# A change to a kernel

A Trainium2 kernel in Tile. Each change is traced through the code before it is run; then its result is given, and at the end why.

## The inputs

From the reference program:

~~~python
D_MODEL = 1024
BATCH = 1
SEQ = 256
DEPTH = 1
MIX_WIDTH = D_MODEL
HEAD_DIM = 64
SWA_Q_HEADS = 8
SWA_KV_HEADS = 2
SWA_GROUP = SWA_Q_HEADS // SWA_KV_HEADS
WINDOW = 128
BLOCK = 128
DIFF_HEADS = 4
DIFF_VDIM = 2 * HEAD_DIM
Q_BLOCK = 128
SWA_Q_COLS = SWA_Q_HEADS * HEAD_DIM
SWA_KV_COLS = SWA_KV_HEADS * HEAD_DIM
DIFF_QK_COLS = DIFF_HEADS * 2 * HEAD_DIM
DIFF_V_COLS = DIFF_HEADS * DIFF_VDIM
IN_COLS = SWA_Q_COLS + 2 * SWA_KV_COLS + 2 * DIFF_QK_COLS + DIFF_V_COLS
SWA_OUT = SWA_Q_HEADS * HEAD_DIM
DIFF_OUT = DIFF_HEADS * DIFF_VDIM
MEM_LEN = 256
CROSS_HEADS = 4
CROSS_HEAD_DIM = D_MODEL // CROSS_HEADS
D_FF = 4 * D_MODEL
ROPE_THETA = 10000.0
NORM_EPS = 1e-5
DEPTH_2 = 2
D_FF_2 = 2816
N_EVEN = (DEPTH_2 + 1) // 2
N_ODD = DEPTH_2 // 2
N_ADA = 9
EPS = 1e-6
NEG_INF = -1e30
CONV_WIDTH = 512
CONV_GROUPS = 8
CONV_TAPS = 3
MLA_HEADS = 8
MLA_NOPE = 64
MLA_ROPE = 32
MLA_V = 64
Q_LORA = 256
KV_LORA = 128
HY_IN = 3 * CONV_WIDTH + Q_LORA + KV_LORA + MLA_ROPE
def setup_inputs(seed=0):
    out = dict(first_inputs(seed))
    for name, value in second_inputs(seed + 1).items():
        if name != "x":
            out[name + "_2"] = value
    return out
def setup_inputs(seed=0):
    import zlib
    import numpy as np
    out = dict(_drawn_inputs(seed))
    spreads = {}
    factors = {'g_mix': 3.006,
     'sinks': 7.919,
     'lambda_q1': 3.711,
     'lambda_k2': 8.0,
     'g_diff': 4.324,
     'g_cross': 8.0,
     'g_mem': 8.0,
     'g_mlp': 3.185,
     'g_final': 2.747,
     'norm_g_2': 5.022,
     'final_g_2': 8.43,
     'hy_q_norm_2': 60.353,
     'hy_kv_norm_2': 64.0,
     'nsa_cmp_pe_2': 57.976,
     'nsa_gate_b_2': 64.0,
     'nsa_cmp_w1_2': 3.115}
    for name, (base, spread) in spreads.items():
        noise = np.random.default_rng([zlib.crc32(name.encode()), seed]).standard_normal(out[name].shape)
        drawn = base * np.exp(spread * noise) if base else spread * noise
        out[name] = __import__('jax').numpy.asarray(drawn.astype(out[name].dtype))
    for name, factor in factors.items():
        out[name] = (out[name] * factor).astype(out[name].dtype)
    return out
~~~

## The kernel

This version passes the check below. Parts that the changes do not touch are left out, as marked.

~~~python
import math
from collections import deque
from contextlib import ExitStack
import numpy as np
import concourse.bass as bass
import concourse.tile as tile
from concourse import mybir
import concourse._compat as _compat
def _warn_once_fixed(msg, *args, **kwargs):
    pass
_compat.warn_once_per_call_stack = _warn_once_fixed
_compat.log.warn_once_per_call_stack = _warn_once_fixed
F = mybir.dt.float32
R = mybir.dt.float32r
B16 = mybir.dt.bfloat16
I32 = mybir.dt.int32
AF = mybir.ActivationFunctionType
OP = mybir.AluOpType
AX = mybir.AxisListType
P = 128
S = 256
D = 1024
KD = D // P
# ... lines 24 to 28 left out
SPLIT_AHEAD = 3
LEAD = 2
def _tiles(w):
    K, M = w.shape
    return w.reshape(K // P, P, M // P, P).transpose(0, 2, 1, 3)
def _units(seq):
    T, _, n = seq.shape
# ... lines 36 to 39 left out
def pack_pairs(w):
    t = _tiles(w)
    K, M = t.shape[:2]
# ... lines 43 to 47 left out
def pack_rows(w, kk):
    K, M = w.shape
# ... lines 50 to 58 left out
def layout(i):
# ... lines 60 to 96 left out
    uq = g("hy_w_uq_2")[0].reshape(256, 8, 96)
    uq = np.concatenate([uq, np.zeros((256, 8, 32), np.float32)], 2).reshape(256, 8 * P)
    a["hy_uq"] = pack_pairs(uq)
    ukv = g("hy_w_ukv_2")[0].reshape(P, 8, P)
# ... lines 101 to 131 left out
def constants():
# ... lines 133 to 154 left out
    inv = np.zeros((P, 2), np.float32)
    inv[:, 0] = f64[p % 32]
    inv[64:96, 1] = f16[(r - 64) % 16]
    sgn = np.zeros((P, 2), np.float32)
    sgn[:, 0] = np.where(p % 64 < 32, -1.0, 1.0)
    sgn[64:96, 1] = np.where(r - 64 < 16, -1.0, 1.0)
    parts = [eye, perm64, permM, kz,
             np.where(ok, 0.0, NEG).reshape(P, 32), ok.reshape(P, 32), inv, sgn]
    join = lambda xs: np.ascontiguousarray(np.concatenate([x.astype(np.float32) for x in xs], 1))
    return join(parts), join([caus, prev, caus, vz.reshape(P, 512)])
class Slices:
    def __init__(self, sizes):
        self.at, o = {}, 0
        for n, s in sizes:
            self.at[n] = (o, o + s)
            o += s
        self.size = o
COLP = Slices([("c", 8), ("g_mix", 8), ("g_cross", 8), ("g_mem", 8), ("g_mlp", 8), ("g_final", 8),
               ("final_g", 8), ("norm_g", 48), ("ada_b", 144), ("conv", 12), ("q_norm", 2),
               ("kv_norm", 1), ("g_diff", 1), ("pe", 32), ("w2k", 128), ("w2v", 128)])
ROWP = Slices([("sinks", 8), ("lq1", 64), ("lk1", 64), ("lq2", 64), ("lk2", 64), ("gate_b", 48)])
# ... lines 176 to 183 stand in the diff
        if j >= len(b) or (i < len(a) and i * len(b) <= j * len(a)):
            out.append(a[i])
            i += 1
        else:
            out.append(b[j])
            j += 1
    return out
class Kernel:
    def __init__(self, tc, ctx, dram, out):
        self.tc, self.nc, self.dram, self.out = tc, tc.nc, dram, out
        pool = lambda n, b, **k: ctx.enter_context(tc.tile_pool(name=n, bufs=b, **k))
        self.const = pool("const", 1)
        self.work = pool("work", 2)
        self.gp = pool("gp", 64)
# ... lines 198 to 204 stand in the diff
        return self.work.tile(shape, dt, name=name, tag=tag or name, bufs=bufs)
    def t(self, name, shape=None, dt=F):
        return self.work.tile(shape or [P, S], dt, name=name, tag="t", bufs=9)
    def c(self, name, shape, dt=F):
# ... lines 209 to 214 stand in the diff
        self.flip ^= 1
        if self.flip:
# ... lines 217 to 219 left out
    def split(self, hi, lo, src):
        self.act(hi, src)
        self.nc.vector.tensor_tensor(lo, src, hi.bitcast(F), OP.subtract)
    def mm(self, out, lhsT, rhs, start=True, stop=True):
# ... lines 224 to 231 left out
    def stream_init(self, steps):
        entries, seen, nreg = [], None, 0
        for s in steps:
# ... lines 235 to 238 left out
            if s.sub is not None:
                entries[-1][3].append(s.sub)
        self.order = sorted(range(len(entries)), key=lambda e: entries[e][0])
        self.entries = entries
        self.live, self.raws, self.next_dma = 0, {}, 0
        self.subs = [(e, n, len(x[3])) for e, x in enumerate(entries) for n in range(len(x[3]))]
        self.next_split = 0
        self.parts = {}
    def issue(self, upto=RAW_BUFS):
        while self.live < upto and self.next_dma < len(self.order):
            e = self.order[self.next_dma]
            name, idx = self.entries[e][1]
            src = self.dram[name]
            n = src.shape[-1]
            t = self.rawp.tile([P, 2048], F, name="raw", tag="raw")
            self.nc.sync.dma_start(t[:, :n], src[idx])
# ... lines 255 to 262 stand in the diff
                assert self.next_split > must
                break
            a, b = self.entries[e][3][n]
            hi = self.hp.tile([P, 1024], R, name="whi", tag="whi")
            lo = self.hp.tile([P, 1024], R, name="wlo", tag="wlo")
            self.split(hi[:, :b - a], lo[:, :b - a], self.raws[e][:, a:b])
            self.parts[self.next_split] = (hi, lo)
# ... lines 270 to 272 left out
            self.next_split += 1
# ... lines 274 to 293 left out
    def pairs(self, name, x, kc, evac, unit0=0, npairs=None):
        steps, state = [], {}
        sub_tiles = 8
        total = npairs * kc * 2
        for s0 in range(0, total, sub_tiles):
            def fn(hi, lo, s0=s0):
                for t in range(s0, s0 + sub_tiles):
                    pr, r = divmod(t, 2 * kc)
                    k, m = divmod(r, 2)
                    if r == 0:
                        state["ps"] = self.ps("mm", [P, 2, S], "mm")
                    o = (t - s0) * P
                    xh, xl = x[0](k), x[1](k)
                    self.mm3(state["ps"][:, m, :], (hi[:, o:o + P], lo[:, o:o + P]), (xh, xl),
                             start=r == 0, stop=k == kc - 1)
                    if r == 2 * kc - 1:
                        evac(pr, state["ps"])
            u, o = divmod(s0 * P, 2048)
            steps.append(Step(fn, (name, unit0 + u), (o, o + 1024)))
        return steps
    def singles(self, name, x, kc, evac, nm=8):
        steps, state = [], {}
        for s0 in range(0, nm * kc, 8):
            def fn(hi, lo, s0=s0):
                for t in range(s0, s0 + 8):
                    m, k = divmod(t, kc)
                    if k == 0:
                        state["ps"] = self.ps("mm", [P, S], "mm")
                    o = (t - s0) * P
                    self.mm3(state["ps"], (hi[:, o:o + P], lo[:, o:o + P]), (x[0](k), x[1](k)),
                             start=k == 0, stop=k == kc - 1)
                    if k == kc - 1:
                        evac(m, state["ps"])
# ... lines 327 to 329 left out
    def rowsteps(self, name, x, width, evac, unit0=0, nk=8, kk=4, sub_k=2):
        steps, state = [], {}
        for k0 in range(0, nk, sub_k):
            def fn(hi, lo, k0=k0):
                if k0 == 0:
                    state["ps"] = [self.ps("mm", [P, 512], "mm") for _ in range(2)]
                for k in range(k0, k0 + sub_k):
                    o = (k - k0) * width
                    for tb in range(2):
                        t = slice(tb * P, tb * P + P)
                        self.mm3(state["ps"][tb][:, :width], (hi[:, o:o + width], lo[:, o:o + width]),
                                 (x[0](k)[:, t], x[1](k)[:, t]), start=k == 0, stop=k == nk - 1, swap=True)
                if k0 + sub_k == nk:
                    for tb in range(2):
                        evac(tb, state["ps"][tb])
# ... lines 345 to 347 left out
    def norm_part(self, st, c, n, xc, gain):
# ... lines 349 to 371 left out
    def norm_sum(self, st, width, eps):
        nc = self.nc
        two = "two" in st
        ps = self.ps("ssum", [P, 4], "O", bufs=1)
# ... lines 376 to 388 left out
        def diag(rr):
            dg = self.t("dg")
            for tb in range(2):
                nc.vector.tensor_scalar(dg[:, tb * P:tb * P + P], self.eye, rr[:, tb:tb + 1], None, op0=OP.mult)
            return dg
        rr = inverse(ps[:, 0:2], eps, "rr")
        if two:
            v = self.w("v2", [P, 2])
            nc.vector.tensor_mul(v, rr, rr)
            nc.vector.tensor_tensor(v, ps[:, 2:4], v, OP.mult)
# ... lines 399 to 403 left out
            st["dg"] = diag(rr)
    def norm_bc(self, st):
# ... lines 406 to 415 stand in the diff
                                               op0=OP.mult, op1=OP.mult)
            else:
                nc.vector.tensor_tensor(t, st["xg"][c], st["rb"], OP.mult)
# ... lines 419 to 435 stand in the diff
            steps.append(Step(part))
        steps += self.take(fill[0])
        steps.append(Step(lambda: self.norm_sum(st, width, eps)))
        steps += self.take(fill[1])
        def f2():
            self.norm_bc(st)
            self.norm_apply(st, n, shift, dst)
            if table is not None:
                self.nc.scalar.preload_act_table(table)
            if after is not None:
# ... lines 446 to 448 left out
        steps += self.take(fill[2])
        return steps
    def h_alloc(self):
        hi = self.work.tile([P, KD, S], R, name="hhi", tag="hhi", bufs=1)
        lo = self.work.tile([P, KD, S], R, name="hlo", tag="hlo", bufs=1)
        self.h = (hi, lo)
    def h_dst(self):
        def dst(c):
            if c == 0:
                self.h_alloc()
            return self.h[0][:, c, :], self.h[1][:, c, :]
        return dst
    def h_src(self):
        return (lambda k: self.h[0][:, k, :], lambda k: self.h[1][:, k, :])
    def take(self, n):
        out = []
        while self.fill and (n > 0 or self.fill[0].unit is None):
            s = self.fill.popleft()
            out.append(s)
            if s.unit is not None:
                n -= 1
        return out
    def take_all(self, r):
        out = []
        while self.fill and self.fill[0].tag <= r:
            out.append(self.fill.popleft())
        return out
    def ada_steps(self, l):
        st = {}
        steps = []
        M = self.M[l]
        def unit(u):
            def fn(raw):
                if u == 0:
                    st["ps"] = self.ps("ada", [P, 512], "ada", bufs=1)
                for b in range(4):
                    if u < 32:
                        r, k, w = u // 8, u % 8, 512
                        self.mm(st["ps"][32 * b:32 * b + 32, :], self.Z[:, k, 31 - r:63 - r],
                                raw[:, b * 512:(b + 1) * 512], start=u == 0, stop=u == 31)
                        continue
                    for kk in range(2):
                        k = 2 * (u - 32) + kk
# ... lines 492 to 502 stand in the diff
                if r == 4:
                    for g in range(4):
# ... lines 505 to 514 left out
                for s in (2 * r, 2 * r + 1):
                    if s in (1, 4, 7):
                        self.nc.vector.scalar_tensor_tensor(
                            M[:, s, :], M[:, s, :], 1.0, self.norm_g[:, l, s // 3, :],
                            op0=OP.add, op1=OP.mult)
                    elif s in (2, 8):
                        self.nc.vector.tensor_scalar(M[:, s, :], M[:, s, :], 0.5, None, op0=OP.mult)
            return fn
        for u in range(36):
            s = Step(unit(u), (f"ada{l}", u), raw=True)
# ... lines 525 to 534 stand in the diff
        if mask == "caus":
            self.mm(ps[:, 0:3:2, :], self.identb, self.mask[:, 0:3:2, :], start=True, stop=False)
        else:
            self.mm(ps, self.identb, self.mask, start=True, stop=False)
        self.mm(ps[:, 0, :], q[:, :P], kz[:, :P], start=False, stop=True)
        self.mm(ps[:, 1:3, :], q[:, P:], kz, start=False, stop=True)
        return ps
    def softmax(self, ps, sink=None, factor=None):
        nc = self.nc
        nm = self.w("nm", [P, 2], bufs=4)
# ... lines 545 to 547 left out
        if sink is not None:
# ... lines 549 to 559 left out
        if factor is not None:
            nc.vector.tensor_tensor(r, r, factor, OP.mult)
        return p, r
    def scale_p(self, p, r):
        nc = self.nc
        nc.vector.tensor_scalar(p[:, 0, :], p[:, 0, :], r[:, 0:1], None, op0=OP.mult)
        nc.vector.tensor_scalar(p[:, 1:3, :], p[:, 1:3, :], r[:, 1:2], None, op0=OP.mult)
    def transp(self, p):
        ps = self.ps("pT", [P, 3, P], "T")
        for s in range(3):
            self.nc.tensor.transpose(ps[:, s, :], p[:, s, :], self.eye)
        t = self.w("pTs", [P, 3 * P], bufs=3)
        self.copy(t, ps.rearrange("p a b -> p (a b)"))
        return t
    def pv(self, o, v0, v1, pT, start=True, stop=True):
        self.mm(o, v0, pT[:, :S], start=start, stop=False)
        self.mm(o[:, P:], v1, pT[:, S:], start=False, stop=stop)
    def rope(self, ps, C, Sn, perm, scale):
        raw = self.t("ra")
        self.act(raw, ps)
        def fin(outs):
            nc = self.nc
            rot = self.ps("rot", [P, S], "S")
            self.mm(rot, perm, raw)
            t1 = self.t("rt1")
            nc.vector.scalar_tensor_tensor(t1, raw, scale, C, op0=OP.mult, op1=OP.mult)
            t2 = self.t("rt2")
            nc.vector.scalar_tensor_tensor(t2, rot, scale, Sn, op0=OP.mult, op1=OP.mult)
            for rows, dst in outs:
                nc.vector.tensor_add(dst[rows], t1[rows], t2[rows])
        return fin
    def split_out(self, ps, name, scale=None):
        hi, lo = self.g(name + "h", R), self.g(name + "l", R)
        if scale is None:
            self.split(hi, lo, ps)
# ... lines 595 to 603 left out
    def load_consts(self):
# ... lines 605 to 616 left out
        k = lambda n: cst[:, CST.at[n][0]:CST.at[n][1]]
        self.eye, self.perm64, self.permM = k("eye"), k("perm64"), k("permM")
        self.kzm, self.cadd, self.cmul = k("kz"), k("cadd"), k("cmul")
        self.inv, self.sgn = k("inv"), k("sgn")
# ... lines 621 to 628 left out
            nc.vector.memset(t, e)
            self.eps[e] = t
    def late_loads(self):
        nc = self.nc
        rowp = self.c("rowp", [P, ROWP.size])
        self.posi = self.w("posi", [P, 2, S], I32, tag="big", bufs=1)
        nc.sync.dma_start(self.posi, self.dram["pos"])
        nc.sync.dma_start(rowp, self.dram["rowp"])
        self.row = lambda n: rowp[:, ROWP.at[n][0]:ROWP.at[n][1]]
        self.issue(2)
        self.mtmp = []
        for n, e in ((0, 384), (384, 640), (640, 896)):
            t = self.w("mtmp", [P, 384], tag="p", bufs=4)
            nc.sync.dma_start(t[:, :e - n], self.dram["cstb"][:, n:e])
            self.mtmp.append((t, n, e))
        self.issue(4)
        self.mem = [self.g(f"mem{c}") for c in range(KD)]
        for c in range(KD):
            nc.sync.dma_start(self.mem[c], self.dram["memT"][:, c, :])
        self.issue()
    def late_consts(self):
# ... lines 650 to 652 left out
        for t, n, e in self.mtmp:
            nc.gpsimd.tensor_copy(mvf[:, n:e], t[:, :e - n])
# ... lines 655 to 689 stand in the diff
        self.sinks = self.row("sinks")
        self.nsinks = self.c("nsinks", [P, 8])
        nc.vector.tensor_scalar(self.nsinks, self.sinks, -1.0, None, op0=OP.mult)
        d = self.w("lam", [P, 2], bufs=1)
        for n in range(2):
            t = self.w("lamt", [P, 64], bufs=1)
            nc.vector.tensor_mul(t, self.row(f"lq{n + 1}"), self.row(f"lk{n + 1}"))
            nc.vector.tensor_reduce(d[:, n:n + 1], t, AX.X, OP.add)
        self.act(d, d, AF.Exp)
        self.lam = self.c("lamc", [P, 1])
        nc.vector.tensor_sub(self.lam, d[:, 0:1], d[:, 1:2])
        nc.vector.tensor_scalar(self.lam, self.lam, 0.8 - 0.6, None, op0=OP.add)
    def first_block(self):
        nc = self.nc
        steps = [Step(self.load_consts)]
        st = {}
        xs = lambda c: self.x[:, c, :]
        gcol = lambda n: (lambda c: self.col(n)[:, c:c + 1])
# ... lines 708 to 726 stand in the diff
        C = lambda: self.tab[0]
# ... lines 728 to 737 left out
        def fin_in(pr):
            def fn():
# ... lines 740 to 750 left out
                for m in range(2):
# ... lines 752 to 757 left out
                    else:
                        hd = 2 * (pr - 5) + m
                        for n in range(2):
# ... lines 761 to 767 stand in the diff
            for n in range(2):
                self.copy(vd[tb][n], ps[:, n * S:(n + 1) * S])
# ... lines 770 to 780 stand in the diff
            def fn():
                j, kv = hd % 4, hd // 4
                ps = self.scores(qr[j], kz[kv], mask="swa")
                p, r = self.softmax(ps, sink=hd)
                self.scale_p(p, r)
                sw[hd] = p
            return Step(fn)
        def sT(hd):
            def fn():
                sw[hd] = self.transp(sw[hd])
            return Step(fn)
# ... lines 792 to 798 stand in the diff
                    o[j] = self.split_out(sw["o"], "o")
            return Step(fn)
        heads = [(j, kv) for j in range(4) for kv in range(2)]
        att = []
        for n in range(8 + 4):
            if n < 8:
                att.append(sS(heads[n][0] + 4 * heads[n][1]))
            if 2 <= n < 10:
                att.append(sT(heads[n - 2][0] + 4 * heads[n - 2][1]))
# ... lines 808 to 817 stand in the diff
            def fn():
                ab = []
                for n in range(2):
                    ps = self.scores(qd[hd], kd[hd, n])
                    ab.append(self.softmax(ps, factor=None if n == 0 else self.lam.to_broadcast([P, 2])))
                (p0, r0), (p1, r1) = ab
                self.scale_p(p1, r1)
                nc.vector.scalar_tensor_tensor(p0[:, 0, :], p0[:, 0, :], r0[:, 0:1], p1[:, 0, :],
                                               op0=OP.mult, op1=OP.subtract)
                nc.vector.scalar_tensor_tensor(p0[:, 1:3, :], p0[:, 1:3, :], r0[:, 1:2], p1[:, 1:3, :],
                                               op0=OP.mult, op1=OP.subtract)
                df[hd] = p0
            return Step(fn)
        def dT(hd):
            def fn():
                df[hd] = self.transp(df[hd])
# ... lines 834 to 852 left out
        def dR():
# ... lines 854 to 862 left out
        def dO(hd):
            def fn():
                tp = self.ps("odT", [P, 2, P], "T")
                od = dall["o"][hd]
                for tb in range(2):
                    nc.tensor.transpose(tp[:, tb, :], od[:, tb * P:tb * P + P], self.eye)
                o[4 + hd] = self.split_out(tp.rearrange("p a b -> p (a b)"), "o", scale=self.gd)
            return Step(fn)
        def gd():
            self.gd = self.c("gd", [P, 1])
            nc.vector.tensor_scalar(self.gd, self.col("g_diff"), 0.8, None, op0=OP.mult)
        datt = [Step(gd)]
        for n in range(4 + 2):
            if n < 4:
                datt.append(dS(n))
            if 1 <= n < 5:
# ... lines 879 to 885 stand in the diff
                ck[2 * pr + m] = self.g("ck")
                self.copy(ck[2 * pr + m], ps[:, m, :])
        def evac_cv(half):
            def fn(tb, ps):
                for n in range(2):
                    t = cv[tb, 2 * half + n] = self.g("cv")
                    self.copy(t, ps[:, n * S:(n + 1) * S])
            return fn
# ... lines 894 to 900 stand in the diff
                if gate is None:
                    nc.vector.tensor_add(xc, ps, xc)
                else:
                    nc.vector.scalar_tensor_tensor(xc, ps, gate(m), xc, op0=OP.mult, op1=OP.add)
                self.norm_part(st, m, KD, xc, gain)
            return evac
# ... lines 907 to 913 stand in the diff
                t = cq[2 * pr + m] = self.g("cq")
                self.act(t, ps[:, m, :], AF.Copy, scale=1.0 / 16)
        cqs = self.pairs("w_cq", h, KD, evac_cq, npairs=4)
        xa = {}
        def xS(hd, tb):
            def fn():
                ps = self.ps("sc", [P, S], "S")
                for n in range(2):
                    self.mm(ps, cq[2 * hd + n][:, tb * P:tb * P + P], ck[2 * hd + n], start=n == 0, stop=n == 1)
                nm = self.w("nm", [P, 2], bufs=4)
                nc.vector.tensor_reduce(nm[:, 0:1], ps, AX.X, OP.max, negate=True)
                p = self.w("p", [P, 3, P], bufs=4).rearrange("p a b -> p (a b)")
                sm = self.w("sm", [P, 2], bufs=4)
                self.act(p[:, :S], ps, AF.Exp, bias=nm[:, 0:1], accum_out=sm[:, 0:1])
                r = self.w("r", [P, 2], bufs=4)
                nc.vector.reciprocal(r[:, 0:1], sm[:, 0:1])
                nc.vector.tensor_scalar(p[:, :S], p[:, :S], r[:, 0:1], None, op0=OP.mult)
                xa[hd, tb] = p
            return Step(fn)
        def xT(hd):
            def fn():
                tp = self.ps("pT", [P, 2, S], "T")
                for tb in range(2):
                    p = xa.pop((hd, tb))
                    for n in range(2):
                        nc.tensor.transpose(tp[:, n, tb * P:tb * P + P], p[:, n * P:(n + 1) * P], self.eye)
                xa[hd] = [self.g("xpT"), self.g("xpT")]
                for n in range(2):
                    self.copy(xa[hd][n], tp[:, n, :])
            return Step(fn)
        def xP(hd):
# ... lines 945 to 951 stand in the diff
            return Step(fn)
        xatt = []
        for n in range(4 + 2):
            if n < 4:
                xatt += [xS(n, 0), xS(n, 1)]
            if 1 <= n < 5:
                xatt += [xT(n - 1)]
            if 2 <= n:
# ... lines 960 to 968 stand in the diff
                t = self.t("ft")
# ... lines 970 to 976 left out
        mlp = self.pairs("w_up", h, KD, evac_up, npairs=16)
        M = self.M[0]
        def two():
            st["two"] = gcol("g_final")
# ... lines 981 to 988 stand in the diff
        def keep_x():
            rb = self.ps("rb1", [P, S], "S")
            self.mm(rb, self.ones, st["dg1"])
            for c in range(KD):
                nc.vector.scalar_tensor_tensor(xs(c), xs(c), self.col("g_final")[:, c:c + 1], rb,
# ... lines 994 to 1000 stand in the diff
        xs = lambda c: self.x[:, c, :]
        first = (l, f) == (0, 0)
        steps = self.norm_steps(st, KD, D, 1e-5 if first else 1e-6, lambda c: M[:, s0, c:c + 1], self.h_dst(),
                                fill=fill, table=AF.Silu, after=self.keep_x if first else None)
        nxt = {(0, 0): lambda c: self.M[0][:, 4, c:c + 1], (0, 1): lambda c: self.M[1][:, 1, c:c + 1],
               (1, 0): lambda c: self.M[1][:, 4, c:c + 1], (1, 1): lambda c: self.col("final_g")[:, c:c + 1]}[l, f]
        gg = self.gg
        def evac(pr, ps):
            s = self.t("ft")
            self.act(s, ps[:, 0, :], AF.Silu)
            nc.vector.tensor_mul(s, ps[:, 1, :], s)
# ... lines 1012 to 1018 stand in the diff
        st, nc = self.st, self.nc
        M = self.M[0]
        xs = lambda c: self.x[:, c, :]
        steps = self.norm_steps(st, KD, D, 1e-6, lambda c: M[:, 3, c:c + 1], self.h_dst(), fill=(1, 1, 2),
                                table=AF.Exp)
        h = self.h_src()
# ... lines 1025 to 1027 left out
        tab = lambda: self.tab[1]
        def evac_z(pr, ps):
            for m in range(2):
# ... lines 1031 to 1041 left out
                else:
# ... lines 1043 to 1050 left out
                    else:
# ... lines 1052 to 1055 left out
                        for j in (1, 2):
                            nc.vector.scalar_tensor_tensor(a, vp[:, j:j + S], cw(j), a, op0=OP.mult, op1=OP.add)
                        nc.vector.tensor_mul(a, src, a)
                        hi, lo = self.g("yh", R), self.g("yl", R)
                        self.split(hi, lo, a)
                        y[c] = (hi, lo)
        zs = self.pairs("hy_in", h, KD, evac_z, npairs=8)
        def kr_fin():
# ... lines 1064 to 1068 left out
        def kdst(c):
            ckvn[c] = (self.g("ckh", R), self.g("ckl", R))
# ... lines 1071 to 1078 stand in the diff
                pend[2 * pr + m] = self.rope(ps[:, m, :], *tab(), self.permM, scale)
        def fin_q(pr):
            def fn():
# ... lines 1082 to 1088 stand in the diff
                self.act(t[0:64], ps[0:64, m, :])
                nc.vector.tensor_copy(t[64:P], z["kr"][64:P])
        qsrc = (lambda k: cqn[k][0], lambda k: cqn[k][1])
        ksrc = (lambda k: ckvn[k][0], lambda k: ckvn[k][1])
        ukv = self.pairs("hy_ukv", ksrc, 1, evac_k, npairs=4)
        def fn_v(hi, lo):
            for tb in range(2):
                ps = self.ps("mm", [P, 512], "mm")
                t = slice(tb * P, tb * P + P)
                self.mm3(ps, (hi[:, :512], lo[:, :512]), (ksrc[0](0)[:, t], ksrc[1](0)[:, t]), True, True, swap=True)
                v[tb] = [self.g("v"), self.g("v")]
                for n in range(2):
# ... lines 1101 to 1107 stand in the diff
                ps = self.scores(q[hd], kz[hd])
                p, r = self.softmax(ps)
                self.scale_p(p, r)
                sw[hd] = p
            return Step(fn)
        def mT(hd):
            def fn():
                sw[hd] = self.transp(sw[hd])
            return Step(fn)
        def mP(hd):
# ... lines 1118 to 1124 stand in the diff
                    y[4 + hd // 2] = self.split_out(sw["o"], "o")
            return Step(fn)
        for n in range(8 + 4):
            if n < 8:
                at.append(mS(n))
            if 2 <= n < 10:
# ... lines 1131 to 1137 stand in the diff
    def uq_steps(self, qsrc, evac_q, fin_q):
        ss = self.pairs("hy_uq", qsrc, 2, evac_q, npairs=4)
        out = []
        for n, s in enumerate(ss):
# ... lines 1142 to 1144 left out
    def nsa(self):
        st, nc = self.st, self.nc
        M = self.M[1]
        xs = lambda c: self.x[:, c, :]
        steps = self.norm_steps(st, KD, D, 1e-6, lambda c: M[:, 3, c:c + 1], self.h_dst(), fill=(1, 1, 2),
                                table=AF.Silu)
        h = self.h_src()
# ... lines 1152 to 1172 left out
        ins = self.pairs("nsa_in", h, KD, evac_in, npairs=6)
# ... lines 1174 to 1185 left out
        vs = self.rowsteps("nsa_v", h, 304, evac_v)
        def cmp1(m):
# ... lines 1188 to 1203 left out
        def cmp2(m):
# ... lines 1205 to 1262 left out
            def fn():
                s = cmp.pop(("p", half))
                tp = self.ps("cT", [P, 2, P], "T")
                for tb in range(2):
                    nc.tensor.transpose(tp[:, tb, :], s[:, tb].rearrange("p j n -> p (j n)"), self.eye)
                t = cmp["pT", half] = self.g("cpT")
                self.copy(t, tp.rearrange("p a b -> p (a b)"))
            return Step(fn)
        sw = {}
        def nS(j, g, b):
            def fn():
                ps = self.scores(q[j], kz[b, g])
                gv = gate["g"].rearrange("p t (h b) -> p t h b", b=3)
                p, r = self.softmax(ps, factor=gv[:, :, 8 * g + j, 1 + b])
                self.scale_p(p, r)
                sw[j, g, b] = p
            return Step(fn)
        def nT(j, g, b):
            def fn():
                sw[j, g, b] = self.transp(sw[j, g, b])
            return Step(fn)
# ... lines 1284 to 1290 stand in the diff
                if g == 1 and b == 1:
                    o[j] = self.split_out(sw["o"], "o")
            return Step(fn)
        items = [(j, g, b) for j in range(8) for b in range(2) for g in range(2)]
        att = []
        for n in range(len(items) + 4):
            if n == len(items) // 2:
                half = len(att)
            if n < len(items):
                att.append(nS(*items[n]))
            if 2 <= n < len(items) + 2:
                att.append(nT(*items[n - 2]))
            if n in (1, 17):
                att.append(cS(n // 17))
            if n in (3, 19):
# ... lines 1306 to 1314 stand in the diff
        return steps
    def finish(self):
        st, nc = self.st, self.nc
        steps = [Step(lambda: self.norm_sum(st, D, 1e-6))]
        def fn():
            self.norm_bc(st)
            for c in range(0, KD, 2):
                for n in (c, c + 1):
                    nc.vector.tensor_tensor(self.x[:, n, :], st["xg"][n], st["rb"], OP.mult)
                nc.sync.dma_start(self.out[:, c:c + 2, :], self.x[:, c:c + 2, :])
        steps.append(Step(fn))
        return steps
    def build(self):
        self.M = [LazyM(self, 0), LazyM(self, 1)]
        self.fill = deque()
        for l in range(2):
            self.fill.extend(self.ada_steps(l))
# ... lines 1332 to 1339 stand in the diff
        steps += self.finish()
        self.run(postpone(steps))
def postpone(steps):
    out, held = [], []
    for s in steps:
        if s.late:
            held.append([s.late, s])
            continue
        out.append(s)
        for h in held:
            h[0] -= 1.0 if s.sub is not None else 0.0 if s.raw else 0.34
        out += [h[1] for h in held if h[0] <= 0]
        held = [h for h in held if h[0] > 0]
    return out + [h[1] for h in held]
class LazyM:
    def __init__(self, k, l):
        self.k, self.l, self.have = k, l, set()
# ... lines 1357 to 1364 left out
def kernel(**inputs):
# ... lines 1366 to 1369 left out
    dram = {}
    for n, a in arrays.items():
        dram[n] = nc.dram_tensor(n, a.shape, mybir.dt.from_np(a.dtype), kind="ExternalInput").ap()
# ... lines 1373 to 1378 left out
~~~

## The check

Each version is built for the chip and then run in the instruction-level simulator with its race detector on. The run must end, and the outputs must be finite and agree with the reference within bounds. A version can fail by a data race, a semaphore race, a deadlock, NaN or inf, wrong values, a read of memory that it has not written, or a refusal by the build. The simulator fills memory that was never written with NaN and refuses most reads of bytes that still belong to an earlier tile. Tile gives a tile its slot at its first write; tiles of one tag take their slots in the order in which the code first writes them, while other ready work may be reordered; a deadlock over slots is found when the kernel is built.

## Change 1, to the kernel above

~~~diff
--- before.py
+++ after.py
@@ -176,8 +176,8 @@
 CST = Slices([("eye", 128), ("perm64", 128), ("permM", 128), ("kz", 32),
               ("cadd", 32), ("cmul", 32), ("inv", 2), ("sgn", 2)])
 class Step:
-    def __init__(self, fn, unit=None, sub=None, raw=False):
-        self.fn, self.unit, self.sub, self.raw, self.late = fn, unit, sub, raw, 0
+    def __init__(self, fn, unit=None, sub=None, raw=False, late=0):
+        self.fn, self.unit, self.sub, self.raw, self.late = fn, unit, sub, raw, late
 def merge(a, b):
     out, i, j = [], 0, 0
     while i < len(a) or j < len(b):
@@ -198,7 +198,7 @@
         self.rawp = pool("rawp", RAW_BUFS)
         self.hp = pool("hp", SPLIT_BUFS)
         self.psum = pool("psum", 2, space=bass.MemoryType.PSUM)
-        self.flip = 0
+        self.flip = self.oflip = 0
     def g(self, name, dt=F, shape=None):
         return self.gp.tile(shape or [P, S], dt, name=name, tag="g")
     def w(self, name, shape, dt=F, tag=None, bufs=2):
@@ -209,6 +209,11 @@
         return self.const.tile(shape, dt, name=name, tag=name)
     def ps(self, name, shape, tag, bufs=2, dt=F):
         return self.psum.tile(shape, dt, name=name, tag=tag, bufs=bufs)
+    def otile(self, other=False):
+        self.oflip ^= 1
+        if other and self.oflip:
+            return self.ps("o", [P, S], "mm")
+        return self.ps("o", [P, S], "O", bufs=1)
     def act(self, out, in_, func=AF.Copy, **k):
         return self.nc.scalar.activation(out, in_, func, **k)
     def copy(self, out, in_):
@@ -255,8 +260,8 @@
             self.raws[e] = t
             self.next_dma += 1
             self.live += 1
-    def pump(self, must):
-        while self.next_split <= must + SPLIT_AHEAD and self.next_split < len(self.subs):
+    def pump(self, must, ahead=SPLIT_AHEAD):
+        while self.next_split <= must + ahead and self.next_split < len(self.subs):
             e, n, cnt = self.subs[self.next_split]
             self.issue()
             if e not in self.raws:
@@ -406,10 +411,10 @@
         rb = self.ps("rb", [P, S], "S")
         self.mm(rb, self.ones, st["dg"])
         st["rb"] = rb
-    def norm_apply(self, st, n, shift, dst):
+    def norm_apply(self, st, n, shift, dst, c0=0, c1=None):
         nc = self.nc
-        lo_of = []
-        for c in range(n):
+        last = None
+        for c in range(c0, c1 or n):
             t = self.t("nt")
             if "two" in st:
                 nc.vector.scalar_tensor_tensor(t, self.x[:, c, :], st["gain"](c), st["rb"],
@@ -419,17 +424,16 @@
             hi, lo = dst(c)
             if shift is None:
                 self.act(hi, t)
-                lo_of.append((nc.vector.tensor_tensor, (lo, t, hi.bitcast(F), OP.subtract), {}))
+                nxt = (nc.vector.tensor_tensor, (lo, t, hi.bitcast(F), OP.subtract), {})
             else:
                 sh = shift(c)
                 self.act(hi, t, AF.Identity, bias=sh)
-                lo_of.append((nc.vector.scalar_tensor_tensor, (lo, t, sh, hi.bitcast(F)),
-                              dict(op0=OP.add, op1=OP.subtract)))
-            if c:
-                f, a, k = lo_of[c - 1]
-                f(*a, **k)
-        f, a, k = lo_of[-1]
-        f(*a, **k)
+                nxt = (nc.vector.scalar_tensor_tensor, (lo, t, sh, hi.bitcast(F)),
+                       dict(op0=OP.add, op1=OP.subtract))
+            if last:
+                last[0](*last[1], **last[2])
+            last = nxt
+        last[0](*last[1], **last[2])
     def norm_steps(self, st, n, width, eps, shift, dst, fill=(1, 1, 1), part=None, table=None, after=None):
         steps = []
         if part:
@@ -492,11 +496,15 @@
                         self.mm(st["ps"][32 * b:32 * b + 32, :256], self.Z[:, k, 27:59],
                                 raw[:, kk * 1024 + b * 256:kk * 1024 + (b + 1) * 256], start=False, stop=u == 35)
             return fn
+        def keep(r):
+            def fn():
+                st["sb"] = self.w("adasb", [P, 512], tag="big", bufs=1)
+                self.act(st["sb"], st["ps"])
+            return fn
         def post(r):
             def fn():
                 M.have.update((2 * r, 2 * r + 1))
-                sb = self.w("adasb", [P, 512], tag="big", bufs=1)
-                self.act(sb, st["ps"])
+                sb = st["sb"]
                 tp = self.ps("adat", [P, 4, P], "T")
                 for c in range(4):
                     self.nc.tensor.transpose(tp[:, c, :], sb[:, c * P:(c + 1) * P], self.eye)
@@ -525,10 +533,11 @@
             s.tag = 10 * l + min(u // 8, 4)
             steps.append(s)
             if u % 8 == 7 or u == 35:
-                s = Step(post(min(u // 8, 4)))
-                s.tag = 10 * l + min(u // 8, 4)
-                s.late = 2
-                steps.append(s)
+                r = min(u // 8, 4)
+                for f, late in ((keep, 0.9), (post, 2.5)):
+                    s = Step(f(r), late=late)
+                    s.tag = 10 * l + r
+                    steps.append(s)
         return steps
     def scores(self, q, kz, tag="S", mask="caus"):
         ps = self.ps("sc", [P, 3, P], tag)
@@ -655,35 +664,37 @@
         self.mask, self.vzm = mv[:, 0:3, :], mv[:, 3:7, :]
         self.identb = self.c("identb", [P, P], B16)
         nc.gpsimd.tensor_copy(self.identb, self.eye)
-    def rope_tables(self):
+    def rope_tables(self, n):
         nc = self.nc
-        self.tab = []
         two_pi = 2 * math.pi
         c1 = 6.28125
         c2 = float(np.float32(np.round((two_pi - c1) * 2 ** 20) / 2 ** 20))
         c3 = float(np.float32(two_pi - c1 - c2))
         magic = 1.5 * 2 ** 23
         pi = float(np.nextafter(np.float32(math.pi), np.float32(0)))
-        hpi = self.c("hpi", [P, 1])
-        nc.vector.memset(hpi, math.pi / 2)
-        for n in range(2):
-            pos = self.t("posf")
-            nc.vector.tensor_copy(pos, self.posi[:, n, :])
-            ang = self.t("rt1")
-            nc.vector.tensor_scalar(ang, pos, self.inv[:, n:n + 1], None, op0=OP.mult)
-            kf = self.t("rt2")
-            nc.vector.tensor_scalar(kf, ang, 1.0 / two_pi, magic, op0=OP.mult, op1=OP.add)
-            nc.vector.tensor_scalar(kf, kf, magic, None, op0=OP.subtract)
-            for cc in (c1, c2, c3):
-                nc.vector.scalar_tensor_tensor(ang, kf, -cc, ang, op0=OP.mult, op1=OP.add)
-            nc.vector.tensor_scalar(ang, ang, pi, -pi, op0=OP.min, op1=OP.max)
-            sn = self.c(f"sin{n}", [P, S])
-            cs = self.c(f"cos{n}", [P, S])
-            self.act(sn, ang, AF.Sin)
-            self.act(kf, ang, AF.Abs)
-            self.act(cs, kf, AF.Sin, scale=-1.0, bias=hpi)
-            nc.vector.tensor_scalar(sn, sn, self.sgn[:, n:n + 1], None, op0=OP.mult)
-            self.tab.append((cs, sn))
+        if n == 0:
+            self.tab = []
+            self.hpi = self.c("hpi", [P, 1])
+            nc.vector.memset(self.hpi, math.pi / 2)
+        pos = self.t("posf")
+        nc.vector.tensor_copy(pos, self.posi[:, n, :])
+        ang = self.t("rt1")
+        nc.vector.tensor_scalar(ang, pos, self.inv[:, n:n + 1], None, op0=OP.mult)
+        kf = self.t("rt2")
+        nc.vector.tensor_scalar(kf, ang, 1.0 / two_pi, magic, op0=OP.mult, op1=OP.add)
+        nc.vector.tensor_scalar(kf, kf, magic, None, op0=OP.subtract)
+        for cc in (c1, c2, c3):
+            nc.vector.scalar_tensor_tensor(ang, kf, -cc, ang, op0=OP.mult, op1=OP.add)
+        nc.vector.tensor_scalar(ang, ang, pi, -pi, op0=OP.min, op1=OP.max)
+        sn = self.c(f"sin{n}", [P, S])
+        cs = self.c(f"cos{n}", [P, S])
+        self.act(sn, ang, AF.Sin)
+        self.act(kf, ang, AF.Abs)
+        self.act(cs, kf, AF.Sin, scale=-1.0, bias=self.hpi)
+        nc.vector.tensor_scalar(sn, sn, self.sgn[:, n:n + 1], None, op0=OP.mult)
+        self.tab.append((cs, sn))
+        if n:
+            return
         self.Z = self.c("Z", [P, 8, 63])
         nc.gpsimd.memset(self.Z, 0.0)
         self.act(self.Z[:, :, 31], self.col("c"), AF.Silu)
@@ -708,19 +719,22 @@
         def first_part():
             for c in range(KD):
                 self.norm_part(st, c, KD, xs(c), gcol("g_mix"))
+            self.pump(0, 0)
         steps += self.norm_steps(st, KD, D, 1e-5, None, self.h_dst(), fill=(0, 0, 0), part=first_part)
-        steps.append(Step(self.late_consts))
-        steps.append(Step(self.rope_tables))
         h = self.h_src()
         hm = {}
         def mdst(c):
             hm[c] = (self.g(f"hmh{c}", R), self.g(f"hml{c}", R))
             return hm[c]
         stm = {}
-        def mem_part():
-            for c in range(KD):
-                self.norm_part(stm, c, KD, self.mem[c], gcol("g_mem"))
-        msteps = self.norm_steps(stm, KD, D, 1e-5, None, mdst, fill=(0, 0, 0), part=mem_part, table=AF.Exp)
+        mparts = [Step(lambda c=c: self.norm_part(stm, c, KD, self.mem[c], gcol("g_mem"))) for c in range(KD)]
+        msum = Step(lambda: self.norm_sum(stm, D, 1e-5))
+        def mapply(c0):
+            def fn():
+                if c0 == 0:
+                    self.norm_bc(stm)
+                self.norm_apply(stm, KD, None, mdst, c0, c0 + 4)
+            return Step(fn)
         hms = (lambda k: hm[k][0], lambda k: hm[k][1])
         qr, kz, va, qd, kd, vd = {}, {}, {}, {}, {}, {}
         pend = {}
@@ -761,7 +775,7 @@
                             kd[hd, n] = self.zeroed("kd", n)
                         outs = [(slice(0, 64), kd[hd, 0]), (slice(64, P), kd[hd, 1])]
                     pend.pop((pr, m))(outs)
-            return Step(fn)
+            return Step(fn, late=1.3)
         ins = self.pairs("w_in", h, KD, evac_in, npairs=7)
         def evac_v(tb, ps):
             vd[tb] = [self.g("vd"), self.g("vd")]
@@ -770,11 +784,9 @@
         vsteps = self.rowsteps("w_in_v", h, 512, evac_v)
         seq = []
         for pr in range(7):
-            seq += ins[2 * pr:2 * pr + 1]
-            if pr:
-                seq.append(fin_in(pr - 1))
-            seq += ins[2 * pr + 1:2 * pr + 2]
-        seq += vsteps[:1] + [fin_in(6)] + vsteps[1:]
+            seq += ins[2 * pr:2 * pr + 2] + [fin_in(pr)]
+        seq += vsteps
+        seq[1:1] = [Step(lambda: self.rope_tables(0)), Step(self.late_consts)]
         o = {}
         sw = {}
         def sS(hd):
@@ -792,7 +804,7 @@
         def sP(hd, j, kv):
             def fn():
                 if kv == 0:
-                    sw["o"] = self.ps("o", [P, S], "O", bufs=1)
+                    sw["o"] = self.otile()
                 v = lambda tb: va[0][:, tb * P + 64 * kv:tb * P + 64 * kv + 64]
                 self.pv(sw["o"][64 * kv:64 * kv + 64, :], v(0), v(1), sw.pop(hd))
                 if kv == 1:
@@ -808,10 +820,12 @@
             if 4 <= n:
                 j, kv = heads[n - 4]
                 att.append(sP(j + 4 * kv, j, kv))
-        cut = 3 * 3
-        steps += seq[:cut]
-        steps += msteps
-        steps += merge(seq[cut:], att)
+        subs = [n for n, x in enumerate(seq) if x.sub is not None]
+        c1, c2, c3 = subs[4], subs[8], subs[10]
+        steps += seq[:c1] + merge(seq[c1:c2], mparts)
+        steps += seq[c2:c2 + 1] + [msum] + seq[c2 + 1:c3 + 1] + [mapply(0), mapply(4)]
+        steps += [Step(lambda: self.nc.scalar.preload_act_table(AF.Exp))]
+        steps += merge(seq[c3 + 1:], att)
         df = {}
         dall = {}
         def dS(hd):
@@ -879,7 +893,7 @@
                 datt.append(dT(n - 1))
             if 2 <= n:
                 datt.append(dP(n - 2))
-        datt += [Step(dR)] + [dO(n) for n in range(4)]
+        dend = [Step(dR)] + [dO(n) for n in range(4)]
         ck, cv = {}, {}
         def evac_ck(pr, ps):
             for m in range(2):
@@ -894,7 +908,7 @@
         csteps = self.pairs("w_ck", hms, KD, evac_ck, npairs=4)
         for half in range(2):
             csteps += self.rowsteps("w_cv", hms, 512, evac_cv(half), unit0=2 * half)
-        steps += merge(csteps, datt)
+        steps += merge(merge(csteps[:12], datt), self.take(6)) + merge(csteps[12:], dend)
         def residual(st, gate, gain):
             def evac(m, ps):
                 xc = self.x[:, m, :]
@@ -907,7 +921,7 @@
         self.residual = residual
         osrc = (lambda k: o[k][0], lambda k: o[k][1])
         steps += self.singles("w_out", osrc, KD, residual(st, None, gcol("g_cross")))
-        steps += self.norm_steps(st, KD, D, 1e-5, None, self.h_dst(), fill=(1, 1, 2), table=AF.Exp)
+        steps += self.norm_steps(st, KD, D, 1e-5, None, self.h_dst(), fill=(1, 1, 1), table=AF.Exp)
         cq = {}
         def evac_cq(pr, ps):
             for m in range(2):
@@ -945,7 +959,7 @@
             def fn():
                 t = xa.pop(hd)
                 for dc in range(2):
-                    ps = self.ps("o", [P, S], "O", bufs=1)
+                    ps = self.otile(True)
                     for n in range(2):
                         self.mm(ps, cv[n, hd][:, dc * P:dc * P + P], t[n], start=n == 0, stop=n == 1)
                     o[2 * hd + dc] = self.split_out(ps, "o")
@@ -960,9 +974,9 @@
                 xatt += [xP(n - 2)]
         steps += cqs[:4]
         steps += merge(cqs[4:], xatt[:2])
-        steps += merge(xatt[2:], self.take(8))
+        steps += merge(xatt[2:], self.take(4))
         steps += self.singles("w_co", osrc, KD, residual(st, None, gcol("g_mlp")))
-        steps += self.norm_steps(st, KD, D, 1e-5, None, self.h_dst(), fill=(1, 1, 2))
+        steps += self.norm_steps(st, KD, D, 1e-5, None, self.h_dst(), fill=(1, 1, 1))
         gg = {}
         def evac_up(pr, ps):
             for m in range(2):
@@ -981,8 +995,7 @@
             g2 = self.c("g2", [P, KD])
             nc.vector.tensor_mul(g2, self.col("g_final"), M[:, 1, :])
             st["gain"] = lambda c: g2[:, c:c + 1]
-        rest = self.take_all(4)
-        steps += merge(mlp, rest)
+        steps += merge(mlp, self.take(8) + [Step(lambda: self.rope_tables(1))])
         steps.append(Step(two))
         steps += self.singles("w_down", gsrc, 32, residual(st, None, None))
         self.st = st
@@ -994,7 +1007,7 @@
                                                op0=OP.mult, op1=OP.mult)
         self.keep_x = keep_x
         return steps
-    def ff(self, l, f, fill):
+    def ff(self, l, f, fill, spread=0):
         st, nc = self.st, self.nc
         M = self.M[l]
         s0 = 0 if f == 0 else 6
@@ -1012,7 +1025,7 @@
             gh, gl = self.g("gh", R), self.g("gl", R)
             self.split(gh, gl, s)
             gg[pr] = (gh, gl)
-        steps += self.pairs(f"w13_{l}{f}", self.h_src(), KD, evac, npairs=22)
+        steps += merge(self.pairs(f"w13_{l}{f}", self.h_src(), KD, evac, npairs=22), self.take(spread))
         steps += self.singles(f"w2_{l}{f}", self.gsrc, 22, self.residual(st, lambda m: M[:, s0 + 2, m:m + 1], nxt))
         return steps
     def hybrid(self):
@@ -1071,8 +1084,7 @@
             return ckvn[c]
         nq = self.norm_steps(stq, 2, 256, 1e-6, None, qdst, fill=(0, 0, 0))
         nk = self.norm_steps(stk, 1, 128, 1e-6, None, kdst, fill=(0, 0, 0), table=AF.Exp)
-        steps += zs[:4]
-        steps += zs[4:5] + [nq[0], nk[0], Step(kr_fin)] + zs[5:6] + [nq[1], nk[1]] + self.take(2)
+        steps += zs[:5] + [nq[0], nk[0]] + zs[5:7] + [nq[1], nk[1], Step(kr_fin)]
         scale = 96 ** -0.5
         def evac_q(pr, ps):
             for m in range(2):
@@ -1082,7 +1094,7 @@
                 for m in range(2):
                     t = q[2 * pr + m] = self.g("q")
                     pend.pop(2 * pr + m)([(slice(0, P), t)])
-            return Step(fn)
+            return Step(fn, late=0.9)
         def evac_k(pr, ps):
             for m in range(2):
                 t = kz[2 * pr + m] = self.g("k")
@@ -1101,7 +1113,7 @@
                     self.copy(v[tb][n], ps[:, n * S:(n + 1) * S])
         ukv.append(Step(fn_v, ("hy_ukv", 0), (1024, 1536)))
         uq = self.uq_steps(qsrc, evac_q, fin_q)
-        steps += zs[6:7] + ukv[:1] + zs[7:8] + ukv[1:] + uq
+        steps += zs[7:8] + uq + ukv + zs[8:9]
         at, sw = [], {}
         def mS(hd):
             def fn():
@@ -1118,7 +1130,7 @@
             def fn():
                 e = hd % 2
                 if e == 0:
-                    sw["o"] = self.ps("o", [P, S], "O", bufs=1)
+                    sw["o"] = self.otile()
                 vv = lambda tb: v[tb][hd // 4][:, (hd % 4) * 64:(hd % 4) * 64 + 64]
                 self.pv(sw["o"][64 * e:64 * e + 64, :], vv(0), vv(1), sw.pop(hd))
                 if e == 1:
@@ -1131,7 +1143,7 @@
                 at.append(mT(n - 2))
             if 4 <= n:
                 at.append(mP(n - 4))
-        steps += merge(at, merge(zs[8:], self.take(6)))
+        steps += merge(at, merge(zs[9:], self.take(4)))
         ysrc = (lambda k: y[k][0], lambda k: y[k][1])
         steps += self.singles("hy_out", ysrc, KD, self.residual(st, lambda m: M[:, 5, m:m + 1], lambda c: M[:, 7, c:c + 1]))
         return steps
@@ -1284,7 +1296,7 @@
         def nP(j, g, b):
             def fn():
                 if g == 0 and b == 0:
-                    ps = sw["o"] = self.ps("o", [P, S], "O", bufs=1)
+                    ps = sw["o"] = self.otile(True)
                     self.mm(ps, cmp["v"][j % 4 // 2][:, j % 2, :], cmp["pT", j // 4], start=True, stop=False)
                 v = lambda tb: vt[tb][:, b * P + 64 * g:b * P + 64 * g + 64]
                 self.pv(sw["o"][64 * g:64 * g + 64, :], v(0), v(1), sw.pop((j, g, b)), start=False, stop=b == 1)
@@ -1306,9 +1318,9 @@
                 att.append(cT(n // 17))
             if 4 <= n:
                 att.append(nP(*items[n - 4]))
-        steps += ins[:2] + [cmp1(0), cmp1(1)] + ins[2:4] + [cmp2(0), cmp2(1)] + vs
-        steps += [Step(lambda: nc.scalar.preload_act_table(AF.Exp))]
-        steps += ins[4:8]
+        steps += ins[:5] + [cmp1(0)] + ins[5:6] + vs[:1] + [cmp1(1)] + vs[1:2] + [cmp2(0)] + vs[2:3] + [cmp2(1)]
+        steps += [Step(lambda: nc.scalar.preload_act_table(AF.Exp))] + vs[3:]
+        steps += ins[6:8]
         steps += merge(ins[8:12], att[:half]) + merge(att[half:], self.take_all(13))
         osrc = (lambda k: o[k][0], lambda k: o[k][1])
         steps += self.singles("nsa_out", osrc, KD, self.residual(st, lambda m: M[:, 5, m:m + 1], lambda c: M[:, 7, c:c + 1]))
@@ -1332,8 +1344,8 @@
         steps = self.first_block()
         steps += self.ff(0, 0, (1, 1, 2))
         steps += self.hybrid()
-        steps += self.ff(0, 1, (1, 1, 2))
-        steps += self.ff(1, 0, (1, 1, 2))
+        steps += self.ff(0, 1, (1, 1, 2), 8)
+        steps += self.ff(1, 0, (1, 1, 2), 8)
         steps += self.nsa()
         steps += self.ff(1, 1, (1, 1, 2))
         assert not self.fill
~~~

### Trace

1. Hunks in order.
- `Step`: takes `late`.
- `otile`: "o" accumulators in PSUM tag "O" (bufs 1), or alternately "mm" (bufs 2).
- `pump`: new parameter `ahead`.
- `norm_apply`: range c0..c1, and `last` instead of a list.
- `ada_steps`: `post` is split into `keep` (first write of `adasb`, tag "big", bufs 1) and `post` (PSUM tag "T"), late 0.9 and 2.5.
- `rope_tables(n)`: one table per call, reading `self.posi[:, n, :]`, with temporaries in tag "t".
- `first_block`: memory norm in pieces, `fin_in` late 1.3, and new merges and `take` counts. `rope_tables(0)` sits near the start of `seq`, `rope_tables(1)` at the end of the `w_up` merge.
- `ff`: `spread`.
- `hybrid`, `nsa`, `build`: reordering, with takes of 4 and 8.

2. `norm_apply`. For c=0, `last` is None, so nothing is emitted and `last = nxt`. For c=1, the lo of chunk 0 is emitted; after the loop, the lo of the last chunk. With c0=0, c1=4 the chunks are 0..3; with c0=4, c1=8 they are 4..7. Every `lo` gets one write, and `norm_bc` runs only at c0 == 0, before both halves. `st["rb"]` (tag "S") is read by both halves. The split is complete.

3. `pump(0, 0)`. The condition `next_split <= 0` gives one split at most. Later pumps continue from `next_split`, so this only brings one split forward. The lines that call `pump` normally are left out, but the counter is shared.

4. `keep` and `post`. Can `post(r)` see the wrong rows? Unit u adds `c` only in row 32b + r, through `self.Z[:, k, 31 - r:63 - r]`; the other rows receive zeros, with `start=u == 0` only once. A copy taken after a few more units still holds row r complete. If `keep(4)` passed `post(3)` in `postpone`, `st["sb"]` would hold a later copy in which row 3 is still right. The values survive.

5. `otile`. `oflip` alternates only the tag. In `sP` and `mP` the call has `other=False`, so there tag "O" is always used. In `xP` and `nP` one tile in two comes from "mm". It is released after `split_out`. The merged `take` steps in cross attention use "ada" and "T", so they do not hold "mm". In `nsa`, pairs are merged with attention: one "mm" tile for pairs plus one for `o` fits two slots. Nothing stops here.

6. Table users. `self.tab[0]` is appended by `rope_tables(0)`, which `seq[1:1]` places after the first half of pair 0, before `evac_in` for that pair finishes in the second half. `self.Z` is written there too, before the first ada unit. `self.tab[1]` is read in `hybrid`, after `first_block`. `self.hpi` is a const tile and stays live. Names are defined in time.

7. The moved read of `posi`. Who owns those bytes until `rope_tables(1)`? `late_loads` has `self.posi = self.w("posi", [P, 2, S], I32, tag="big", bufs=1)`. `keep` has `st["sb"] = self.w("adasb", [P, 512], tag="big", bufs=1)`. Both come from `self.work`, under one tag with one slot: 2·256·4 = 2048 bytes against 512·4 = 2048 bytes. So the first `adasb` can be written only after the last access of `posi`. Before the change both reads of `posi` came in the early `rope_tables` step, ahead of any fill step. Now the second read is in the `mlp` merge. The question is whether a `keep` comes before it.

8. Count of units in code order. `merge(merge(csteps[:12], datt), self.take(6))` takes u0..u5. The norm after `w_out` has fill=(1, 1, 1): u6, u7, u8. At u7, `u % 8 == 7`, so `keep(0)` and `post(0)` follow; the next `take(1)` collects them ahead of u8, since it appends whatever leads the deque and only counts steps with a unit. The cross attention `take(4)` takes u9..u12. The norm before `mlp` takes u13, u14, u15. `self.take(8)` takes u16..u23, with `keep(1)`, `post(1)`, `keep(2)` and `post(2)` around them, then the list ends with `Step(lambda: self.rope_tables(1))`. `keep(0)` is thus emitted around the norm after `w_out` (late 0.9 moves it by at most a few steps), a whole cross attention and half of `w_up` before the `tensor_copy(pos, self.posi[:, n, :])` for n = 1. `keep(1)` and probably `keep(2)` precede it too.

9. Can the scheduler pull the `rope_tables(1)` copy ahead of `keep(0)`? Its input is ready, but its output `pos = self.t("posf")` has tag "t" with bufs=9, and tiles of one tag are first written in code order. Between `keep(0)` and that copy lie eight "nt" tiles for each of two norms, a "dg" for each, and "ft" tiles of `evac_up`. These must all be written first. So is any of them dependent on `keep(0)`?

10. Dependency chain from `keep(0)`. `post(0)` transposes `sb` into `tp = self.ps("adat", [P, 4, P], "T")`, so the first write of that "T" tile waits for `keep(0)`. Each `xT` then takes `self.ps("pT", [P, 2, S], "T")`, later in code order, so its first write waits behind "adat". `xP` needs `xa[hd]` from `xT`; `w_co` needs `o` from `xP`; its residual feeds the next norm, and that norm feeds its "nt" tiles and `w_up`. The "posf" tile stands behind those in tag "t". Late 2.5 for `post(0)` is spent by about three sub steps or seven plain ones; `cqs` has 8 sub steps before the attention finishes, so `post(0)` stays ahead of the later `xT` at least.

11. A second chain gives the same. u8 writes the "ada" PSUM tile that `keep(0)` reads, and if emitted after it must wait for it. Its raw tile stays held, as do those of u9..u15, and the weight stream shares tag "raw". The value of `RAW_BUFS` is left out, so this chain is supporting only; the "T" chain stands without it.

12. Closing the cycle: `keep(0)` write → slot of `posi` → `posi` release → copy in `rope_tables(1)` → "t" order → second norm → `w_co` → `xP` → `xT` → "T" order → `post(0)` → `keep(0)`. All edges come from slots and data, so no issue order avoids it. It does not become a stale read, because a slot's release depends on all accessors of its tile, the later copy included.

13. Remaining places, briefly. `fin_in` late 1.3 delays `pend.pop`, with each key distinct; the exact rope tile lifetimes are in left-out lines. `hybrid` keeps all of `zs`: [:5], [5:7], [7:8], [8:9], [9:]. `nsa` keeps `ins`: [:5], [5:6], [6:8], [8:12]; and `vs`: 1+1+1+rest. Memory parts precede `msum`, which precedes `mapply`, which precedes `csteps`. No earlier failure appears.

14. Weighing. The only fault found is the one-slot tag "big", needed by `adasb` while `posi` still has a reader much later. It is certain in code order and met while the schedule is built, before any values exist. The forecast is a slot deadlock at build.

Verdict before the run: it deadlocks (chance of passing: 4 in 100).

### Result

The version deadlocked.

~~~text
DeadlockException: Deadlock detected!
Tile adasb_2336 (needed by I-2337, InstActivation from kernel.py::218) is waiting for a slot of tag 'big' of pool 'work' (bufs=1); all of that tag's slots are held by posi_87.
Tile raw_2374 (needed by I-2375, InstDMACopy from kernel.py::259) is waiting for a slot of tag 'raw' (without tag= or offset=, a tile's tag is its name) of pool 'rawp' (bufs=5); all of that tag's slots are held by raw_2170, raw_2242, raw_2260, raw_2303, raw_2309.
If the tiles on a line above must be live at the same time, raise bufs= for their tag or give some of them another tag.
  line 1386, in kernel: with tile.TileContext(nc) as tc:
~~~

## Trying a fix

Steps 7 and 12 found this fault: `adasb_2336`, first written by I-2337, is `keep(0)`'s copy, and `posi_87` holds the one "big" slot until `rope_tables(1)`. The second line, `raw_2374` behind five held raw tiles, is the backlog that step 11 describes.

~~~diff
--- before.py
+++ after.py
@@ -677,6 +677,10 @@
             self.hpi = self.c("hpi", [P, 1])
             nc.vector.memset(self.hpi, math.pi / 2)
-        pos = self.t("posf")
-        nc.vector.tensor_copy(pos, self.posi[:, n, :])
+            self.pos1 = self.c("cos1", [P, S])
+            nc.vector.tensor_copy(self.pos1, self.posi[:, 1, :])
+            pos = self.t("posf")
+            nc.vector.tensor_copy(pos, self.posi[:, 0, :])
+        else:
+            pos = self.pos1
         ang = self.t("rt1")
         nc.vector.tensor_scalar(ang, pos, self.inv[:, n:n + 1], None, op0=OP.mult)
@@ -688,5 +692,5 @@
         nc.vector.tensor_scalar(ang, ang, pi, -pi, op0=OP.min, op1=OP.max)
         sn = self.c(f"sin{n}", [P, S])
-        cs = self.c(f"cos{n}", [P, S])
+        cs = self.c("cos0", [P, S]) if n == 0 else self.pos1
         self.act(sn, ang, AF.Sin)
         self.act(kf, ang, AF.Abs)
~~~

Both reads of `posi` now sit in `rope_tables(0)`, ahead of every ada unit, so "big" is free for `keep(0)`. The second positions wait in the const tile `cos1`, which the last cosine later overwrites in place of its own allocation, after `ang` has read it. No space is added, and Tile orders that overwrite. The remaining risk is a second fault hidden behind the deadlock, such as a slot shortage in the delayed steps or the left-out lines. Chance of passing: 86 in 100.

The patched version deadlocked.

~~~text
DeadlockException: Deadlock detected!
Tile raw_8176 (needed by I-8177, InstDMACopy from kernel.py::259) is waiting for a slot of tag 'raw' (without tag= or offset=, a tile's tag is its name) of pool 'rawp' (bufs=5); all of that tag's slots are held by raw_7727, raw_7801, raw_7879, raw_7965, raw_8066.
Tile rt1_8143 (needed by I-8144, InstTensorScalarPtr from kernel.py::594) is waiting for a slot of tag 't' of pool 'work' (bufs=9); all of that tag's slots are held by cu_8060, ra_8081, ra_8083, ra_8098, ra_8100, ra_8119, ra_8121, ra_8136, ra_8138.
Tile rot_8157 (needed by I-8158, InstMatmult from kernel.py::229) is waiting for a slot of tag 'S' of pool 'psum' (bufs=2); all of that tag's slots are held by rot_8141, rot_8149.
If the tiles on a line above must be live at the same time, raise bufs= for their tag or give some of them another tag.
[cut]
~~~

### A second try, on top of the first

The first fault is gone: no line printed before the cut names "big". Another that it hid now shows, in `hybrid`. `hy_uq` has 4·2·2 = 16 tiles, so two sub steps of two pairs; each makes four `ra` tiles. `fin_q` with `late=0.9` is likely listed behind its own sub step, but `postpone` holds it until the second has run. Eight `ra` from 8081 to 8138, with `cu_8060`, fill the nine "t" slots; `rot_8141` follows at once. Its `rt1_8143` must be written before the first `ra` is freed. `rot_8149` holds the other "S" slot, `rot_8157` waits, and `raw_8176` is backlog. A repair must free the first four `ra` before the next four. Dropping this delay does so without space.

~~~diff
--- before.py
+++ after.py
@@ -1099,5 +1099,5 @@
                     t = q[2 * pr + m] = self.g("q")
                     pend.pop(2 * pr + m)([(slice(0, P), t)])
-            return Step(fn, late=0.9)
+            return Step(fn)
         def evac_k(pr, ps):
             for m in range(2):
~~~

With no delay, each sub step's two `fin_q` calls run before the next sub step. At most four `ra`, `cu_8060` and two rope temporaries then need "t" together, seven of nine. `fin_in` keeps its 1.3: its sub steps bring two `ra` per two subs, so about four are live, and it was not named. The risks are the cut part of the message, the left-out body of `uq_steps`, and a later shortage in `nsa`, whose order also changed. Chance of passing: 83 in 100.

The patched version passed the check.

The run confirms both patches for the check; the patched version was not run on a chip. They cure the slot deadlocks, and give up the 0.9 delay of `fin_q`, a part of the change. The order inside `uq_steps` was a guess at left-out lines. "A repair must free the first four": false, another tag for `ra` with eight free slots, such as "g", would also do. "backlog that step 11 describes": step 11 holds the tiles of eight units, but `rawp` has five slots.

## Why change 1 failed

A slot is released only after the last access of its tile, so a read moved behind another tile of the same one-slot tag keeps that tile from being written until the read is done. It is a deadlock where the read must itself wait for that write, here through tags "T" and "t" and the data between them. The rule comes from the stated slot rules and the message. In the passing kernel one early `rope_tables` call read both halves before any ada step.

The second fault follows the same rule within tag "t": a delayed consumer keeps its inputs live, and it deadlocks when no slot of their tag is left and it needs one before it can release any of them. In the passing kernel `fin_q` carried no delay, so nothing held it past its place in the list.

On a chip. The build stops while the instructions are being ordered, so no program exists and nothing reaches a chip.

The trace in hindsight. Steps 7 and 8 decided the first fault: one "big" slot and a reader behind `keep(0)`. False in step 8: "the next `take(1)` collects them ahead of u8"; `take` goes on while the next unit is None, so the same take collects them, and `keep(1)`, `post(1)` come with u15, not with `take(8)`. Also "half of `w_up`": the merge of 32 with 11 items puts 30 steps first. False in step 9: "eight "nt" tiles for each of two norms" and "a "dg" for each"; `keep(0)` lands after `cqs[0]`, so only the norm after `w_co` lies between. The "T"/"t" cycle survives this. False in step 11: that the raw tile of u8 "stays held, as do those of u9..u15"; after `postpone` u8 comes before `cqs[0]` and so before `keep(0)`, which it need not wait for, and five slots cannot hold the tiles of eight units. Step 13 weighed the delay of `fin_in` but passed over the one of `fin_q`, and "The only fault found" in step 14 left a second one, which the first patch brought to light.

To carry over. When a change moves the last read of a tile later, by moving a step or by giving it `late`, list every other tile of its tag and count, after `take`, `merge` and `postpone`, whether one of them is first written before that read with no free slot. Then ask whether the read must wait for that write, for example through data or through the order of another tag; if it must, and no other slot of the tag can come free without that write, the build deadlocks.
